# A change to a kernel

A Trainium2 kernel in raw Bass. Each change is traced through the code before it is run; then its result is given, and at the end why.

## The inputs

From the reference program:

~~~python
D_MODEL = 1024
BATCH = 1
SEQ = 256
DEPTH = 2
N_A_LAYERS = DEPTH // 2
N_B_LAYERS = DEPTH - N_A_LAYERS
N_DENSE_LAYERS = (DEPTH + 1) // 2
N_MOE_LAYERS = DEPTH // 2
A_HEADS = 8
A_HEAD_DIM = D_MODEL // A_HEADS
A_WIDTH = A_HEADS * A_HEAD_DIM
A_CHUNK = 32
B_HEADS = 16
B_KV_HEADS = 4
B_GROUP = B_HEADS // B_KV_HEADS
B_HEAD_DIM = D_MODEL // B_HEADS
CMP_BLOCK = 32
CMP_STRIDE = 16
CMP_HIDDEN = 256
SEL_BLOCK = 32
N_SELECT = 8
WINDOW = 512
Q_BLOCK = 64
N_BRANCH = 3
D_FF = 2816
N_EXPERTS = 8
TOP_K = 2
D_FF_EXPERT = 3584
NORM_EPS = 1e-6
SEL_BIG = 1e9
TINY = 1e-30
kernel_name = "yoco_hgrn2_nsa_moe_trunk"
_drawn_inputs = setup_inputs
def setup_inputs(seed: int = 0) -> dict:
    key = jax.random.key(seed)
    ks = jax.random.split(key, 25)
    dh = B_HEAD_DIM
    kv_cols = 6 * B_KV_HEADS * dh
    nsa_cols = B_HEADS * dh + N_BRANCH * B_HEADS
    return {
        "x": _normal(ks[0], (BATCH, SEQ, D_MODEL), 1.0),
        "norm_mix": 1.0 + _normal(ks[1], (DEPTH, D_MODEL), 0.02),
        "norm_ffn": 1.0 + _normal(ks[2], (DEPTH, D_MODEL), 0.02),
        "hgrn_w_in": _normal(ks[3], (N_A_LAYERS, D_MODEL, 4 * A_WIDTH), D_MODEL ** -0.5),
        "hgrn_w_out": _normal(ks[4], (N_A_LAYERS, A_WIDTH, D_MODEL), A_WIDTH ** -0.5),
        "hgrn_g_norm": 1.0 + _normal(ks[5], (N_A_LAYERS, A_HEAD_DIM), 0.02),
        "hgrn_lb_logits": _normal(ks[6], (N_A_LAYERS, A_WIDTH), 0.5),
        "kv_norm": 1.0 + _normal(ks[7], (D_MODEL,), 0.02),
        "kv_w": _normal(ks[8], (D_MODEL, kv_cols), D_MODEL ** -0.5),
        "cmp_pos_k": _normal(ks[9], (CMP_BLOCK, dh), 0.1),
        "cmp_w1_k": _normal(ks[10], (CMP_BLOCK * dh, CMP_HIDDEN), (CMP_BLOCK * dh) ** -0.5),
        "cmp_w2_k": _normal(ks[11], (CMP_HIDDEN, dh), CMP_HIDDEN ** -0.5),
        "cmp_pos_v": _normal(ks[12], (CMP_BLOCK, dh), 0.1),
        "cmp_w1_v": _normal(ks[13], (CMP_BLOCK * dh, CMP_HIDDEN), (CMP_BLOCK * dh) ** -0.5),
        "cmp_w2_v": _normal(ks[14], (CMP_HIDDEN, dh), CMP_HIDDEN ** -0.5),
        "k_norm": 1.0 + _normal(ks[15], (N_BRANCH, dh), 0.02),
        "nsa_w_in": _normal(ks[16], (N_B_LAYERS, D_MODEL, nsa_cols), D_MODEL ** -0.5),
        "nsa_w_out": _normal(ks[17], (N_B_LAYERS, B_HEADS * dh, D_MODEL), (B_HEADS * dh) ** -0.5),
        "nsa_q_norm": 1.0 + _normal(ks[18], (N_B_LAYERS, dh), 0.02),
        "ffn_w_gu": _normal(ks[19], (N_DENSE_LAYERS, D_MODEL, 2 * D_FF), D_MODEL ** -0.5),
        "ffn_w_down": _normal(ks[20], (N_DENSE_LAYERS, D_FF, D_MODEL), D_FF ** -0.5),
        "moe_router": _normal(ks[21], (N_MOE_LAYERS, D_MODEL, N_EXPERTS), D_MODEL ** -0.5),
        "moe_w_gu": _normal(ks[22], (N_MOE_LAYERS, N_EXPERTS, D_MODEL, 2 * D_FF_EXPERT), D_MODEL ** -0.5),
        "moe_w_down": _normal(ks[23], (N_MOE_LAYERS, N_EXPERTS, D_FF_EXPERT, D_MODEL), D_FF_EXPERT ** -0.5),
    }
def setup_inputs(seed=0):
    import zlib
    import numpy as np
    out = dict(_drawn_inputs(seed))
    spreads = {}
    factors = {'hgrn_g_norm': 3.165,
     'kv_norm': 5.166,
     'cmp_pos_k': 5.886,
     'k_norm': 4.073,
     'nsa_q_norm': 8.0,
     'cmp_pos_v': 7.895}
    for name, (base, spread) in spreads.items():
        noise = np.random.default_rng([zlib.crc32(name.encode()), seed]).standard_normal(out[name].shape)
        drawn = base * np.exp(spread * noise) if base else spread * noise
        out[name] = __import__('jax').numpy.asarray(drawn.astype(out[name].dtype))
    for name, factor in factors.items():
        out[name] = (out[name] * factor).astype(out[name].dtype)
    return out
~~~

## The kernel

This version passes the check below. Parts that the changes do not touch are left out, as marked.

~~~python
from contextlib import ExitStack
import concourse.bass as bass
import numpy as np
from concourse import mybir
F32 = mybir.dt.float32
F32R = mybir.dt.float32r
BF16 = mybir.dt.bfloat16
U8 = mybir.dt.uint8
I32 = mybir.dt.int32
ALU = mybir.AluOpType
ACT = mybir.ActivationFunctionType
AX = mybir.AxisListType
P = 128
T, D = 256, 1024
TB, KD = T // P, D // P
# ... lines 16 to 18 left out
FF, FFE, NE = 2816, 3584, 8
# ... lines 20 to 38 left out
N_QUART = 4 * N_GU + FF // P
N_PLACE = ((6, 0), (6, 2), (0, 0), (0, 2), (1, 0), (1, 2), (6, 0))
N_PLACE_FREE = (2, 2, 4, 4, 6, 6, 4)
KV_BANK = (4, 5, 6, 7, 0, 1)
KT_BANK = (6, 7, 0, 1)
Q_BANK = (0, 1, 6, 7)
QT_BANK = ((4, 5), (2, 3), (4, 5), (4, 5))
# ... lines 46 to 51 stand in the diff
C_KPOS = C_QPOS + TB * NH * 2
C_CMASK = C_KPOS + TB * 2
C_CPOS = C_CMASK + TB * 32
C_TIE = C_CPOS + 2
C_HALF = C_TIE + 64
C_EBASE = C_HALF + 8
C_ONE = C_EBASE + TB * NE
C_ALL = C_ONE + 1
# ... lines 60 to 64 left out
def constants():
# ... lines 66 to 68 left out
    f[:, C_IOTA:C_IOTA + P] = p
# ... lines 70 to 72 left out
    for tb in range(TB):
# ... lines 74 to 84 left out
    f[:, C_TIE:C_TIE + 64] = (np.arange(8)[None, :] < np.arange(8)[:, None]).reshape(1, 64)
# ... lines 86 to 103 left out
def trunk(nc, x, norm_mix, norm_ffn, hgrn_w_in, hgrn_w_out, hgrn_g_norm, kv_norm, kv_w,
# ... lines 105 to 107 left out
    with ExitStack() as ctx:
# ... lines 109 to 116 left out
        xs = sb("xs", [P, TB, D])
        at_xT = -(-nc.sbuf_base // 32) * 32
        xT = sb("xT", [P, KD, T])
        cf = sb("cf", [P, C_ALL])
        cu = sb("cu", [P, MLEV, P], U8)
        cb = sb("cb", [P, 4 * P + 1], BF16)
        sel_b = sb("sel_b", [P, (TB + 1) * NE], BF16)
        gain = sb("gain", [P, 48])
        gnar = sb("gnar", [P, 4])
        small = sb("small", [P, 512])
        at_arena = -(-nc.sbuf_base // 32) * 32
        arena = sb("arena", [P, ARENA])
        bank = ctx.enter_context(nc.psum_tensor("bank", [P, 8, 512], F32))
        class Area:
            def __init__(self, at=0):
                self.at = at
            def __call__(self, *dims):
                n = int(np.prod(dims))
                v = arena[:, self.at:self.at + n]
                self.at += n
                assert self.at <= ARENA, self.at
# ... lines 138 to 142 left out
        def over(name, shape, at):
            return nc.alloc_sbuf_tensor_at(name, shape, F32R, offset=at)
# ... lines 145 to 154 left out
        n_arena = [over(f"n_arena{n}", [P, QUART], at_arena + 4 * at) for n, at in enumerate((5632, 6656, 9600, 10624))]
# ... lines 156 to 158 left out
        ident = cf[:, C_ID:C_ID + P]
        A = Area()
# ... lines 161 to 169 left out
        A = Area(2 * N_GU * T)
        f_sl = A(4, 256)
        f_hm = A(2, TB, 256)
        A = Area()
# ... lines 174 to 179 left out
        b_cS = arena[:, A.at:A.at + 4 * P].rearrange("p (j t) -> p j t", j=4)
        b_cin = A(TB * D)[:, 0:CB * NG * NCMP].rearrange("p (j g c) -> p j g c", g=NG, c=NCMP)
        b_gate = A(TB, 48)
        U = A.at
# ... lines 184 to 195 left out
        A = Area(U + 2 * 8 * DA + 512)
# ... lines 197 to 199 left out
        A = Area()
        m_sel, m_cnt, m_lg, m_pos, m_row = A(TB + 1, NE), A(TB, NE), A(TB, NE), A(TB, NE), A(TB, NE)
        m_cmp, m_cmp2 = A(TB, NE, NE), A(TB, NE, NE)
        m_one, m_two, m_pick = A(2, TB, NE), A(2, TB, NE), A(2, TB)
        m_wt = A(2, TB)
        m_wr = A(KD, NE)
        m_P = A(TB, P)
# ... lines 207 to 213 left out
        m_rT = arena[:, 6144:6144 + KD * T].rearrange("p (k t) -> p k t", k=KD)
# ... lines 215 to 225 left out
        ss_ready, rs_ready, xs_ready = sem("ss_ready"), sem("rs_ready"), sem("xs_ready")
# ... lines 227 to 252 left out
        lg_ps, lg_shift, lg_exp, sel_ready, rank_ps, route_ready = (
            sem(n) for n in ("lg_ps", "lg_shift", "lg_exp", "sel_ready", "rank_ps", "route_ready"))
        raw_full = [sem(f"raw_full{n}") for n in range(RAWS)]
        hi_ready, lo_ready, w_free = sem("hi_ready"), sem("lo_ready"), sem("w_free")
        zero_made, x_zero, idx_ready, P_ready, x_put, x_full, x_ps, x_hi_ok, x_lo_ok = (
            sem(n) for n in ("zero_made", "x_zero", "idx_ready", "P_ready", "x_put", "x_full", "x_ps", "x_hi_ok", "x_lo_ok"))
# ... lines 259 to 264 left out
        dve_step, act_step, pool_step = sem("dve_step"), sem("act_step"), sem("pool_step")
        init_ok, masks_ok, neg_ok = sem("init_ok"), sem("masks_ok"), sem("neg_ok")
        S_SS, S_MS, S_RS = 0, 8, 16
# ... lines 268 to 274 left out
        S_NEG = 450
# ... lines 276 to 285 left out
        def inverse(i, tb):
            at = S_SS + 3 * (2 * i + tb) + 2
# ... lines 288 to 363 left out
        def _(sp):
# ... lines 365 to 403 left out
            for a in range(2):
                sp.dma_start(x_rows.rearrange("(n p) c -> p n c", p=P)[:, :, 512 * a:512 * a + 512],
                             b_zero.unsqueeze(1).broadcast_to([P, 2 * NE, 512])).then_inc(x_zero, 16)
                sp.dma_start(y_rows.rearrange("(n q p) c -> q p n c", q=2, p=P)[1, :, :, 512 * a:512 * a + 512],
                             b_zero.unsqueeze(1).broadcast_to([P, NE, 512])).then_inc(x_zero, 16)
# ... lines 409 to 444 left out
        def _(pool):
            step = Steps(pool, pool_step)
            pool.dma_start(cf[:], const_f32).then_inc(const_in, 16)
            masks = arena[:, 2048:2048 + (MLEV + 1) * P]
            pool.wait_ge(const_in, 16)
            def inverse_rms(sums, n, width, got, count, told):
# ... lines 451 to 453 left out
                pool.tensor_tensor(small[:, sums + 2 * n:sums + 3 * n], mean,
                                   cf[:, C_HALF:C_HALF + n], ALU.pow).then_inc(told, 1)
# ... lines 456 to 462 left out
            pool.tensor_copy(cb[:, 0:P], cf[:, C_ID:C_ID + P]).then_inc(masks_ok, 1)
            pool.memset(cb[:, P:2 * P], 0.0).then_inc(masks_ok, 1)
            pool.tensor_copy(cb[:, 2 * P:3 * P], masks[:, MLEV * P:]).then_inc(masks_ok, 1)
            pool.tensor_copy(cb[:, 3 * P:4 * P], cf[:, C_TRI:C_TRI + P]).then_inc(masks_ok, 1)
            pool.tensor_copy(cb[:, 4 * P:4 * P + 1], cf[:, C_ONE:C_ONE + 1]).then_inc(masks_ok, 1)
# ... lines 468 to 474 left out
            for tb in range(TB):
                pool.wait_ge(rs_ready, 5 + tb)
# ... lines 477 to 481 left out
            pool.dma_start(y_rows[(NE - 1) * ROWS:(NE - 1) * ROWS + P, :].rearrange("p (a c) -> p a c", a=2),
                           b_zero.unsqueeze(1).broadcast_to([P, 2, 512])).then_inc(y_out, 16)
# ... lines 484 to 501 left out
            def all_experts(E0, q):
                if q:
                    pool.wait_ge(x_ps, 2 * E0)
                    pool.dma_start(m_xg, rows(x_rows, 0, q)).then_inc(x_full, 16)
                with pool.Fori(0, NE - 1) as e:
                    E = e + E0
                    pool.wait_ge(x_ps, E * 2 + 2)
# ... lines 509 to 512 left out
                pool.wait_ge(y_out, 16 * (E0 + NE))
# ... lines 514 to 516 left out
            pool.wait_ge(xs_ready, 4)
            for j in range(2):
                for tb in range(TB):
                    n = TB * j + tb
                    pool.indirect_dma_start(x_rows, bass.IndirectOffsetOnAxis(m_idx[:, n:n + 1], 0),
                                            xs[:, tb, :], None).then_inc(x_put, 16)
# ... lines 523 to 532 left out
        def _(act):
# ... lines 534 to 560 left out
            def weight_high(*ss):
                for s in ss:
# ... lines 563 to 565 left out
                    act.activation(v_quarter(s)[2], v_quarter(s)[0], ACT.Copy).then_inc(v_hi, 1)
            act.wait_ge(xT_dve, 2)
            act.wait_ge(xT_act, 2)
            act.activation(f_xhi[:, :, :], xT[:, :, :], ACT.Copy).then_inc(v_hi, 1)
# ... lines 570 to 586 left out
            act.wait_ge(xs_ready, 2)
            act.wait_ge(xT_ps, 4)
            u = 0
            for n in range(9):
# ... lines 591 to 604 left out
                if n < 8:
# ... lines 606 to 608 left out
                    act.activation(dst, bank[:, n % 4, :], ACT.Copy).then_inc(qv_taken, 1)
# ... lines 610 to 617 left out
            def o_turned(j):
                tb, grp = divmod(j, 2)
                act.wait_ge(oT_ps, j + 1)
                act.activation(a_oT[:, 4 * grp:4 * grp + 4, P * tb:P * tb + P],
                               bank[:, 4 + j, :].rearrange("p (k t) -> p k t", k=4),
                               ACT.Copy, scale=gain[:, G_HG:G_HG + 1]).then_inc(oT_act, 1)
# ... lines 624 to 632 left out
            def round_to(n):
                for d in range(quarters[0], min(n, N_QUART)):
# ... lines 635 to 637 left out
                    act.activation(f_whi[d % F_PARTS][:, :], quarter(d)[0], ACT.Copy).then_inc(q_hi, 1)
# ... lines 639 to 650 left out
            for n in range(N_GU + 1):
                round_to(min(4 * n + 6, 4 * N_GU + F_PARTS))
                if n < N_GU:
                    for j in (2 * n, 2 * n + 1):
# ... lines 655 to 657 left out
                        act.wait_ge(rs_ready, 3 + j % 2)
                        act.activation(f_sl[:, j % 4, :], bank[:, j % 4, 0:256], ACT.Silu,
                                       scale=inverse(1, j % 2)).then_inc(sl_ready, 1)
                if n:
                    act.wait_ge(hT_ps, n)
                    act.activation(f_hhi[:, 2 * n - 2:2 * n, :].rearrange("p b t -> p (b t)"), bank[:, 4 + (n - 1) % 2, :],
                                   ACT.Copy).then_inc(f_h_ok, 1)
# ... lines 665 to 672 left out
            def weight_high(*ss):
                for s in ss:
# ... lines 675 to 677 left out
                    act.activation(n_high(s), n_quarter(s)[0], ACT.Copy).then_inc(q_hi, 1)
            def rows_high(j):
# ... lines 680 to 682 left out
                for k in range(k0, k0 + 4):
                    last = act.activation(n_xhi[:, k, P * tb:P * tb + P], bank[:, j, P * (k - k0):P * (k - k0) + P],
                                          ACT.Copy, scale=gain[:, G_KV + k:G_KV + k + 1])
                last.then_inc(f_x_ok, 1)
            def query_rows_high(half):
# ... lines 688 to 690 left out
                act.activation(q_xhi[:, 4 * half:4 * half + 4, :], xT[:, 4 * half:4 * half + 4, :],
                               ACT.Copy).then_inc(f_x_ok, 1)
# ... lines 693 to 704 left out
            for j in range(6):
# ... lines 706 to 720 left out
                act.wait_ge(rs_ready, 5 + tb)
                if it == 0:
                    act.activation(b_raw[:, tb, 0:512].rearrange("p (g v d) -> p v g d", v=2, g=NG),
                                   bank[:, KV_BANK[j], :].rearrange("p (v g d) -> p v g d", v=2, g=NG),
                                   ACT.Copy, scale=inverse(2, tb)).then_inc(kv_raw, 1)
                else:
                    if j > 2:
                        act.wait_ge(kv_ss, j - 2)
                    step(act.activation(b_v[:, it - 1, tb, :], bank[:, KV_BANK[j], 256:512], ACT.Copy,
                                        scale=inverse(2, tb)))
                    act.activation(b_sq[:, 0:256], bank[:, KV_BANK[j], 0:256], ACT.Square,
                                   scale=inverse(2, tb)).then_inc(kv_sq, 1)
# ... lines 733 to 740 left out
            for tb in range(TB):
                act.wait_ge(neg_ok, tb + 1)
                act.activation(b_gate[:, tb, :], bank[:, 6, 64 * tb:64 * tb + 48], ACT.Exp,
                               scale=small[:, S_NEG + tb:S_NEG + tb + 1]).then_inc(gate_exp, 1)
            def q_square(n):
# ... lines 746 to 750 left out
                act.activation(b_sq[:, :], bank[:, Q_BANK[n], :], ACT.Square, scale=inverse(2, n // 2)).then_inc(q_sq, 1)
# ... lines 752 to 765 left out
            def turned_copied(u):
# ... lines 767 to 769 left out
                act.activation(b_pT[:, u % 2, 4:8, :], bank[:, 5, :].rearrange("p (n t) -> p n t", n=4),
                               ACT.Copy).then_inc(pT_act, 1)
            def heads_copied(tb, g):
                act.wait_ge(heads_ps, NG * tb + g + 1)
                act.activation(xT[:, 2 * g:2 * g + 2, P * tb:P * tb + P],
                               heads_bank(g).rearrange("p (k t) -> p k t", k=2), ACT.Copy).then_inc(heads_ok, 1)
# ... lines 776 to 778 left out
            act.activation(xs[:, 0, 0:DH], bank[:, 2, 0:DH], ACT.Square,
# ... lines 780 to 796 left out
            for s in range(PARTS):
                act.wait_ge(q_ps, 4)
                act.wait_ge(raw_full[s], 16)
                act.activation(w_hi[s][:, :], raw[:, s, :], ACT.Copy).then_inc(hi_ready, 1)
            heads_copied(1, NG - 1)
            def turned_gained(tb, b, k0, count):
                act.wait_ge(n3_ps, count)
                for k in range(k0, k0 + 4):
                    last = act.activation(m_rT[:, k, P * tb:P * tb + P], bank[:, b, P * (k - k0):P * (k - k0) + P],
                                          ACT.Copy, scale=gain[:, G_FFN1 + k:G_FFN1 + k + 1])
                last.then_inc(n3_act, 1)
            act.dma_start(m_wr, moe_router[0].rearrange("(k p) c -> p k c", p=P)).then_inc(wr_in, 16)
            squared(3, 0, 10)
# ... lines 810 to 815 stand in the diff
            def split_to(n, E):
                for s0 in range(splits[0], n):
                    s, E1 = split_part(act, s0, E)
                    act.activation(w_hi[s % PARTS][:, :], raw[:, s % RAWS, :], ACT.Copy).then_inc(hi_ready, 1)
                splits[0] = n
            def gathered(half, G, b=7):
                act.wait_ge(x_ps, G * 2 + (half + 1))
                for k in range(4 * half, 4 * half + 4):
                    last = act.activation(x_hi[:, k, :], bank[:, b, P * (k % 4):P * (k % 4) + P], ACT.Copy,
                                          scale=gain[:, G_FFN1 + k:G_FFN1 + k + 1])
                last.then_inc(x_hi_ok, 1)
            def hidden(c, E):
                act.wait_ge(e_hT_ps, E * NCH + (c + 1))
                act.activation(t_hi[:, c % 2, :, :], bank[:, 4, :], ACT.Copy).then_inc(t_hi_ok, 1)
            def expert(e, E, q, last=False):
                ahead = 0 if last else PARTS
                for c in range(NCH):
# ... lines 833 to 840 left out
                    if last and not q and c == 2:
                        split_to(2 * gu_item(2, 1) + 1 + PARTS, E)
                        act.wait_ge(PT_ps, 1)
                        act.activation(m_PT[:, :], bank[:, 7, 0:T], ACT.Copy).then_inc(PT_ready, 1)
                split_to(min(2 * gu_item(NCH - 1, 1) + 1 + PARTS, HALVES + ahead), E)
                if not last:
                    gathered(0, E + 1)
                split_to(min(2 * down_item(NCH - 2) + PARTS, HALVES + ahead), E)
                hidden(NCH - 1, E)
                if not last:
                    gathered(1, E + 1)
# ... lines 852 to 857 left out
                if last and not q:
                    for half in range(2):
                        if half:
                            act.wait_ge(*used(HALVES - 1, E))
                        act.activation(m_y[:, 512 * half:512 * half + 512], bank[:, 5 + half, :], ACT.Copy).then_inc(y_ready, 1)
                else:
                    act.activation(m_y[:, :], bank[:, 5:7, :].rearrange("p b n -> p (b n)"), ACT.Copy).then_inc(y_ready, 1)
                splits[0] = ahead
            def all_experts(E0, q):
# ... lines 867 to 873 stand in the diff
                    expert(e, e + E0, q)
                expert(NE - 1, E0 + NE - 1, q, True)
            all_experts(0, 0)
            act.wait_ge(route_ready, 3)
            most = act.value_load(flag[0:1, 0:1], min_val=0, max_val=T)
            with act.If(most > P):
# ... lines 880 to 882 left out
        def _(dve):
            step = Steps(dve, dve_step)
            def norm(i):
                for tb in range(TB):
                    dve.wait_ge(rs_ready, 2 * i + tb + 1)
                    dve.tensor_scalar(xs[:, tb, :], h[:, tb, :],
                                      small[:, S_SS + 3 * (2 * i + tb) + 2:S_SS + 3 * (2 * i + tb) + 3],
                                      None, ALU.mult).then_inc(xs_ready, 1)
# ... lines 891 to 924 left out
            def take_pairs(n, grp):
                for tb in range(TB):
# ... lines 927 to 931 left out
                    else:
                        ins = dve.copy_predicated(a_st[:, grp, tb, :, :],
                                                  cu[:, n, :].unsqueeze(1).broadcast_to([P, 4, P]),
# ... lines 935 to 937 left out
            for n in range(1, 9):
                m = LEVELS[n]
                for grp in range(2):
# ... lines 941 to 943 left out
                    end = c_[:, :, 0, m - 1:m].broadcast_to([P, nb, m])
                    if m > 1:
                        dve.tensor_tensor(x_[:, :, 0, :], end, c_[:, :, 0, :], ALU.subtract).then_inc(dist_ready, 1)
                for grp in range(2):
# ... lines 948 to 950 left out
                    end = c_[:, :, 0, m - 1:m].broadcast_to([P, nb, m])
# ... lines 952 to 956 left out
                    if n < 8:
                        step(dve.tensor_tensor(c_[:, :, 1, :], c_[:, :, 1, :], end, ALU.add))
# ... lines 959 to 962 left out
            for j in range(4):
# ... lines 964 to 966 left out
                dve.tensor_reduce(small[:, st:st + 4], a_sq[:, j, :].rearrange("p (n d) -> p n d", n=4),
                                  AX.X, ALU.add).then_inc(oss_ready, 1)
# ... lines 969 to 973 left out
                dve.tensor_tensor(d3, d3, small[:, st + 8:st + 12].unsqueeze(2).broadcast_to([P, 4, DH_A]),
# ... lines 975 to 983 left out
            def residual(first, j):
# ... lines 985 to 988 left out
                dve.tensor_tensor(dst, dst, made, ALU.add).then_inc(h_ready, 1)
# ... lines 990 to 1062 left out
            def normed(j, n, width, job_sem, ss, rs, st, src, dst, told, pos):
                dve.wait_ge(job_sem, j + 1)
                dve.tensor_reduce(small[:, st:st + n], b_sq[:, 0:n * width].rearrange("p (n d) -> p n d", n=n),
                                  AX.X, ALU.add).then_inc(ss, 1)
# ... lines 1067 to 1084 left out
            def query_sums(n):
                dve.wait_ge(q_sq, n + 1)
                st = S_Q + 24 * n
                dve.tensor_reduce(small[:, st:st + 8], b_sq.rearrange("p (n d) -> p n d", n=8), AX.X, ALU.add).then_inc(q_ss, 1)
# ... lines 1089 to 1161 left out
            dve.tensor_copy(b_kca[:, DH:DA], cf[:, C_CPOS:C_CPOS + 2]).then_inc(kca_ready, 1)
            for tb in range(TB):
                dve.wait_ge(gate_exp, tb + 1)
                step(dve.tensor_scalar(b_gate[:, tb, :], b_gate[:, tb, :], 1.0, None, ALU.add))
# ... lines 1166 to 1176 left out
            def compressed_masked(tb):
# ... lines 1178 to 1180 left out
                dve.tensor_tensor(b_cp, bank[:, 5, :].rearrange("p (n c) -> p n c", n=NH),
                                  cf[:, C_CMASK + 32 * tb:C_CMASK + 32 * tb + 32].unsqueeze(1)
                                  .broadcast_to([P, NH, 32]), ALU.add).then_inc(cs_taken, 1)
                dve.wait_ge(cs_taken, tb + 1)
            def compressed_shifted(tb):
                st = S_CM + 48 * tb
                step(dve.tensor_reduce(small[:, st:st + 16], b_cp, AX.X, ALU.max))
                step(dve.tensor_scalar(small[:, st:st + 16], small[:, st:st + 16], NEG / 10, None, ALU.max))
                dve.tensor_tensor(b_cp, b_cp, small[:, st:st + 16].unsqueeze(2).broadcast_to([P, NH, 32]),
                                  ALU.subtract).then_inc(cs_shift, 1)
            def compressed_probs(tb):
                st = S_CM + 48 * tb
                dve.wait_ge(cs_exp, tb + 1)
                step(dve.tensor_reduce(small[:, st + 16:st + 32], b_cp, AX.X, ALU.add))
# ... lines 1195 to 1199 left out
                dve.tensor_tensor(b_cp, b_cp, small[:, st + 16:st + 32].unsqueeze(2).broadcast_to([P, NH, 32]),
# ... lines 1201 to 1206 left out
            def maxima(u):
# ... lines 1208 to 1210 left out
                step(dve.tensor_reduce(small[:, st:st + n], src, AX.X, ALU.max))
                dve.tensor_scalar(small[:, st:st + n], small[:, st:st + n], -1.0, None, ALU.mult).then_inc(max_ready, 1)
            def normalized(u):
# ... lines 1214 to 1226 left out
                dve.tensor_tensor(p3, p3, small[:, st + 16:st + 16 + n].unsqueeze(2).broadcast_to([P, n, w]),
# ... lines 1228 to 1234 left out
            def added(j):
# ... lines 1236 to 1238 left out
                dve.tensor_tensor(dst, dst, bank[:, OUT_BANK[j], :], ALU.add).then_inc(h_ready, 1)
            def scaled(tb):
                dve.wait_ge(rs_ready, 6 + tb + 1)
                dve.tensor_scalar(xs[:, tb, :], h[:, tb, :], small[:, S_SS + 3 * (6 + tb) + 2:S_SS + 3 * (6 + tb) + 3],
                                  None, ALU.mult).then_inc(xs_ready, 1)
            def turned_gained(tb, b, k0, n, count):
                dve.wait_ge(n3_ps, count)
                for k in range(k0, k0 + n):
                    last = dve.tensor_scalar(m_rT[:, k, P * tb:P * tb + P], bank[:, b, P * (k - k0):P * (k - k0) + P],
# ... lines 1248 to 1289 left out
                if u == 5:
                    compressed_probs(1)
            dve.memset(sel_b[:, TB * NE:], 0.0)
            added(0)
            added(1)
            scaled(0)
            added(2)
# ... lines 1297 to 1327 stand in the diff
            step(dve.tensor_tensor(m_row, m_pos, cf[:, C_EBASE:C_EBASE + TB * NE].rearrange("p (b e) -> p b e", b=TB), ALU.add))
            step(dve.tensor_tensor(m_two, m_one, m_row.unsqueeze(1).broadcast_to(two), ALU.mult))
            step(dve.tensor_reduce(m_pick, m_two, AX.X, ALU.add))
            dve.tensor_copy(m_idx[:, :], m_pick.rearrange("p j b -> p (j b)")).then_inc(idx_ready, 1)
            step(dve.tensor_tensor(m_two, m_one, m_lg.unsqueeze(1).broadcast_to(two), ALU.mult))
            step(dve.tensor_reduce(m_wt, m_two, AX.X, ALU.add))
            dve.tensor_tensor(m_wt[:, 1, :], m_wt[:, 1, :], m_wt[:, 0, :], ALU.subtract).then_inc(lg_shift, 1)
            rest_early(2, 12)
            dve.tensor_reduce(small[:, S_L + 4:S_L + 5], bank[:, 5, 16:24], AX.X, ALU.max).then_inc(route_ready, 2)
# ... lines 1337 to 1339 left out
            step(dve.tensor_scalar(m_wt[:, 0, :], m_wt[:, 1, :], 1.0, None, ALU.add))
# ... lines 1341 to 1352 left out
            def gathered(half, G, b=7):
                dve.wait_ge(x_hi_ok, G * 2 + (half + 1))
                for k in range(4 * half, 4 * half + 4):
                    last = dve.scalar_tensor_tensor(x_lo[:, k, :], bank[:, b, P * (k % 4):P * (k % 4) + P],
                                                    gain[:, G_FFN1 + k:G_FFN1 + k + 1], x_hi[:, k, :].bitcast(F32),
                                                    ALU.mult, ALU.subtract)
                last.then_inc(x_lo_ok, 1)
# ... lines 1360 to 1364 left out
            def shares():
                two = [P, 2, TB, NE]
                step(dve.tensor_tensor(m_two, m_one, m_pos.unsqueeze(1).broadcast_to(two), ALU.mult))
                step(dve.tensor_reduce(m_rank, m_two, AX.X, ALU.add))
                step(dve.scalar_tensor_tensor(m_over, m_rank, float(P), m_wt, ALU.is_ge, ALU.mult))
                step(dve.tensor_tensor(m_mix, m_wt, m_over, ALU.subtract))
                step(dve.scalar_tensor_tensor(m_mix, m_pick, float((NE - 1) * ROWS), m_mix, ALU.is_lt, ALU.mult))
                step(dve.tensor_tensor(m_7, m_one[:, :, :, NE - 1], m_wt, ALU.mult))
                step(dve.tensor_tensor(m_w7, m_7[:, 0, :], m_7[:, 1, :], ALU.add))
                for tb in range(TB):
                    last = dve.tensor_scalar(m_PW[:, tb, :], cf[:, C_IOTA:C_IOTA + P], m_pos[:, tb, NE - 1:NE],
                                             m_w7[:, tb:tb + 1], ALU.is_equal, ALU.mult)
                last.then_inc(PW_ready, 1)
            def mix(tb, j, weights):
                return dve.scalar_tensor_tensor(h[:, tb, :], m_got[:, tb, j, :], weights[:, j, tb:tb + 1], h[:, tb, :],
                                                ALU.mult, ALU.add)
            def expert(e, E, q, last=False):
# ... lines 1382 to 1399 left out
                if not last:
                    gathered(0, E + 1)
                split_to(min(2 * down_item(NCH - 2) + PARTS, HALVES + ahead), E)
                hidden(NCH - 1, E)
                if not last:
                    gathered(1, E + 1)
                split_to(HALVES + ahead, E)
                splits[0] = ahead
            def all_experts(E0, q):
# ... lines 1409 to 1415 stand in the diff
                expert(NE - 1, E0 + NE - 1, q, True)
            all_experts(0, 0)
            for half in range(2):
                for tb in range(TB):
                    j = 2 * half + tb
                    dve.wait_ge(sc_ps, j + 1)
                    dst = h[:, tb, 512 * half:512 * half + 512]
                    dve.tensor_tensor(dst, dst, bank[:, j, :], ALU.add).then_inc(sc_taken, 1)
# ... lines 1424 to 1434 left out
        def _(pe):
            mm, tp = nc.tensor.matmul, nc.tensor.transpose
# ... lines 1437 to 1441 left out
            def norm():
                for tb in range(TB):
                    pe.wait_ge(xs_ready, tb + 1)
                    for k in range(KD):
                        last = tp(bank[:, k // 2, 256 * (k % 2) + P * tb:256 * (k % 2) + P * tb + P],
                                  xs[:, tb, P * k:P * k + P], ident)
# ... lines 1448 to 1458 left out
            for j in range(8):
# ... lines 1460 to 1464 left out
                for hh in range(2):
                    c0 = (2 * (j % 2) + hh) * P
                    for k in range(KD):
                        if j == 0 and hh == 0 and k % 2 == 0:
                            pe.wait_ge(xT_act if k % 4 else xT_dve, k // 4 + 1)
                        last = mm(bank[:, j % 4, 256 * hh:256 * hh + 256], cols(i)[:, k, c0:c0 + P],
                                  xT[:, k, :], start=k == 0, stop=k == KD - 1)
                last.then_inc(proj_ready, 1)
            def pairs(n, grp):
# ... lines 1474 to 1480 left out
                for tb in range(TB):
                    for hh in range(4):
                        hd = 4 * grp + hh
                        b = 4 + 2 * grp + tb
                        if n == MLEV:
                            if tb == 0:
                                last = mm(bank[:, b, P * hh:P * hh + P], a_kl[:, hd, 0:P], a_ql[:, hd, P:T],
# ... lines 1488 to 1490 left out
                        last = mm(bank[:, b, P * hh:P * hh + P], (a_kl if m > 1 else a_k)[:, hd, ts],
                                  (a_ql if m else a_q)[:, hd, ts], start=True, stop=True)
                last.then_inc(pair_ps, 1)
            for n in range(9):
                if n < 8:
                    it, tb = divmod(n, 2)
                    pe.wait_ge(qv_taken, n + 1)
                    for a in range(2):
                        s = 4 * it + 2 * a
                        pe.wait_ge(v_hi, s + 3)
                        for kind in range(3):
# ... lines 1502 to 1506 left out
                            for k in range(4 * a, 4 * a + 4):
                                w = v_quarter(s + k % 4 // 2)[1 if kind == 1 else 2]
                                last = mm(bank[:, n % 4, :], x_[:, k, P * tb:P * tb + P],
# ... lines 1510 to 1515 left out
            def recurrent_out(j):
                tb, grp = divmod(j, 2)
                pe.wait_ge(pair_taken, 17 + grp)
                for hh in range(4):
                    cs = slice(512 * grp + P * hh, 512 * grp + P * hh + P)
                    dst = bank[:, j, P * hh:P * hh + P]
                    if tb:
                        mm(dst, a_so[:, grp, hh, :], a_v[:, 0, cs], start=True, stop=False)
                    last = mm(dst, a_st[:, grp, tb, hh, :], a_v[:, tb, cs], start=not tb, stop=True)
                last.then_inc(o_ps, 1)
            def out_hgrn(j, ks=range(KD)):
                tb, c = divmod(j, 2)
                arrived(I_HOUT + c)
                for k in ks:
                    last = mm(bank[:, j, :], a_oT[:, k, P * tb:P * tb + P], cols(I_HOUT + c)[:, k, :],
# ... lines 1531 to 1674 left out
            for j in range(CB):
                w = slot(I_CMP + j // 16).rearrange("p (j c) -> p j c", j=16)
                for kv in range(2):
                    ps = slice(DH * kv, DH * kv + DH)
                    last = mm(bank[0:NG * NCMP, 4 + kv, 0:CH], b_cin[ps, j, :, :].rearrange("p g c -> p (g c)"),
# ... lines 1680 to 1686 left out
            for tb in range(TB):
                for k in range(KD):
                    last = mm(bank[:, 6, 64 * tb:64 * tb + 48], xT[:, k, P * tb:P * tb + P], b_wg[:, k, :],
# ... lines 1690 to 1699 left out
            def query(n, halves=(0, 1)):
                it, tb = n % 2, n // 2
                for a in halves:
# ... lines 1703 to 1706 left out
                    for kind, (x_, w) in enumerate(((q_xhi, wh), (q_xlo, wh), (q_xhi, wl))):
# ... lines 1708 to 1711 left out
                        for k in range(4 * a, 4 * a + 4):
                            last = mm(bank[:, Q_BANK[n], :], x_[:, k, P * tb:P * tb + P], w[k % 4],
# ... lines 1714 to 1722 left out
            def compressed_scores(tb):
                for g in range(NG):
                    last = mm(bank[32 * g:32 * g + 32, 4, :], b_kc[0:DA, 32 * g:32 * g + 32],
# ... lines 1726 to 1738 left out
            def scores(u, js):
                tb, g, br = unit(u)
                dst = score_banks(u)
                for j in js:
                    if j % 2 == 0 and br is None:
                        mm(dst[:, j // 2, :], cb[:, 0:P], cb[:, 2 * P:3 * P].unsqueeze(1).broadcast_to([P, 4, P]),
                           start=True, stop=False)
                    if j % 2 == 0 and br is not None:
                        mm(dst[:, j // 2, :], cb[:, 0:P], cb[:, P:3 * P].unsqueeze(1).broadcast_to([P, 2, 2 * P]),
# ... lines 1748 to 1750 left out
                    last = mm(dst[:, j // 2, 256 * (j % 2):256 * (j % 2) + 256], q, k, start=False, stop=j % 2 == 1)
# ... lines 1752 to 1761 left out
            def attend(u):
# ... lines 1763 to 1766 left out
                for x in range(2):
                    for par in range(2):
# ... lines 1769 to 1771 left out
                        last = mm(dst, v, pT, start=x == 0 and br != 1, stop=False)
                last.then_inc(av_ps, 1)
            def compressed_attend(tb, g):
                pe.wait_ge(cpT_ready, tb + 1)
                for par in range(2):
                    dst = heads_bank(g)[DH * par:DH * par + DH, :]
                    last = mm(dst, b_vc[:, g, :], b_cpT.rearrange("p (j a) t -> p a j t", a=2)[:, par, :, :],
                              start=False, stop=True)
                last.then_inc(heads_ps, 1)
            def turn_rows(tb, b, k0, n):
                for k in range(k0, k0 + n):
                    last = tp(bank[:, b, P * (k - k0):P * (k - k0) + P], h[:, tb, P * k:P * k + P], ident)
# ... lines 1784 to 1790 stand in the diff
            def out_half(j, ks=range(KD)):
                tb, c = divmod(j, 2)
                arrived(I_OUT + c)
                for k in ks:
                    last = mm(bank[:, OUT_BANK[j], :], xT[:, k, P * tb:P * tb + P], cols(I_OUT + c)[:, k, :],
                              start=k == 0, stop=k == KD - 1)
# ... lines 1797 to 1801 left out
            for kv in range(2):
                for half in range(2):
                    last = mm(bank[:, 2, DH * kv:DH * kv + DH], b_hid[:, kv, half, :], b_w2[:, kv, half, :],
# ... lines 1805 to 1878 left out
            out_half(3, range(4, 8))
            pe.wait_ge(wr_in, 64)
            pe.wait_ge(n3_dve, 1)
            pe.wait_ge(n3_act, 1)
            router(0, 0, 8)
            pe.wait_ge(n3_act, 2)
            router(1, 0, 4)
# ... lines 1886 to 1906 stand in the diff
                    last = tp(bank[:, b, P * (k % 4):P * (k % 4) + P], m_xg[:, P * k:P * k + P], ident)
                last.then_inc(x_ps, 1)
            def product(dst, s, E, hi, lo, width, start, stop, told=None):
                pe.wait_ge(hi_ready, E * HALVES + (s + 1))
                wh, wl = part_of(s, w_hi), part_of(s, w_lo)
                order = [(k, n, b) for n in range(3) for k in range(HALF // width) for b in range(len(dst))]
                if told:
                    order.sort(key=lambda at: at[2])
                for k, n, b in order:
# ... lines 1916 to 1919 left out
                    last = mm(out_, x_[k], w[:, k, 512 * b:512 * b + 512],
# ... lines 1921 to 1944 left out
            def scatter():
                pe.wait_ge(PT_ready, 1)
                for half in range(2):
                    pe.wait_ge(y_ready, NE + 1 + half)
                    for tb in range(TB):
                        mm(bank[:, 2 * half + tb, :], m_PT[:, P * tb:P * tb + P], m_y[:, 512 * half:512 * half + 512],
# ... lines 1951 to 1979 left out
                down(NCH - 1, E, told=bank5_done if last and not q else None)
            def all_experts(E0, q):
                if q:
                    pe.wait_ge(sc_taken, 4)
                    pe.wait_ge(y_ready, E0 + 2)
                    turn_x(0, E0)
# ... lines 1986 to 1994 stand in the diff
            all_experts(0, 0)
            scatter()
            pe.wait_ge(route_ready, 3)
            most = pe.value_load(flag[0:1, 0:1], min_val=0, max_val=T)
            with pe.If(most > P):
                all_experts(NE, 1)
# ... lines 2001 to 2019 left out
~~~

## The check

Each version is built for the chip and then run in the instruction-level simulator with its race detector on. The run must end, and the outputs must be finite and agree with the reference within bounds. A version can fail by a data race, a semaphore race, a deadlock, NaN or inf, wrong values, a read of memory that it has not written, or a refusal by the build. The simulator fills memory that was never written with NaN and refuses most reads of bytes that still belong to an earlier tile.

## Change 1, to the kernel above

~~~diff
--- before.py
+++ after.py
@@ -46,6 +46,7 @@
 UNITS = 12
 OUT_BANK = (0, 1, 4, 5)
 DOWN_BANK = (6, 7, 2, 3)
+LG_BANK = (6, 3)
 ROWS = 2 * P
 C_ID, C_IOTA, C_TRI = 0, 128, 256
 C_QPOS = 384
@@ -810,6 +811,9 @@
             turned_gained(0, 3, 4, 2)
             turned_gained(1, 0, 0, 3)
             squared(3, 1, 12)
+            act.wait_ge(rs_ready, 8)
+            act.activation(xs[:, 1, :], h[:, 1, :], ACT.Copy,
+                           scale=small[:, S_SS + 23:S_SS + 24]).then_inc(xs_ready, 1)
             act.wait_ge(lg_shift, 1)
             act.activation(m_wt[:, 1, :], m_wt[:, 1, :], ACT.Exp).then_inc(lg_exp, 1)
             splits = [0]
@@ -867,7 +871,7 @@
                 if q:
                     split_to(PARTS, E0)
                 gathered(0, E0)
-                gathered(1, E0, 6)
+                gathered(1, E0, 6 if q else 4)
                 splits[0] = PARTS
                 with act.Fori(0, NE - 1) as e:
                     act.activation(small[:, 506:507], cf[:, C_ONE:C_ONE + 1], ACT.Silu)
@@ -1297,31 +1301,35 @@
             turned_gained(0, 2, 0, 4, 1)
             rest_early(0, 11)
             rest_early(1, 11)
+            def chosen(tb):
+                square = [P, NE, NE]
+                cmp_, gt_, lg = m_cmp[:, tb, :, :], m_cmp2[:, tb, :, :], m_lg[:, tb, :]
+                tie = cf[:, C_TIE:C_TIE + 64].rearrange("p (e j) -> p e j", e=NE)
+                at = S_SS + 3 * (6 + tb) + 2
+                dve.wait_ge(rs_ready, 6 + tb + 1)
+                dve.wait_ge(lg_ps, tb + 1)
+                step(dve.tensor_scalar(lg, bank[:, LG_BANK[tb], 0:NE], small[:, at:at + 1], None, ALU.mult))
+                mine, other = lg.unsqueeze(2).broadcast_to(square), lg.unsqueeze(1).broadcast_to(square)
+                step(dve.tensor_tensor(cmp_, other, mine, ALU.is_equal))
+                step(dve.tensor_tensor(cmp_, cmp_, tie, ALU.mult))
+                step(dve.tensor_tensor(gt_, other, mine, ALU.is_gt))
+                step(dve.tensor_tensor(cmp_, cmp_, gt_, ALU.add))
+                step(dve.tensor_reduce(m_cnt[:, tb, :], cmp_, AX.X, ALU.add))
+                dve.tensor_scalar(sel_b[:, NE * tb:NE * tb + NE], m_cnt[:, tb, :], 2.0, None,
+                                  ALU.is_lt).then_inc(sel_ready, 1)
+            def placed(tb):
+                step(dve.tensor_scalar(m_sel[:, tb, :], m_cnt[:, tb, :], 2.0, None, ALU.is_lt))
+                dve.wait_ge(rank_ps, tb + 1)
+                step(dve.tensor_copy(m_pos[:, tb, :], bank[:, 5, NE * tb:NE * tb + NE]))
+                dve.tensor_scalar(m_P[:, tb, :], cf[:, C_IOTA:C_IOTA + P], m_pos[:, tb, 0:1], m_sel[:, tb, 0:1],
+                                  ALU.is_equal, ALU.mult).then_inc(P_ready, 1)
             added(3)
+            chosen(0)
             turned_gained(1, 1, 4, 2, 4)
             turned_gained(1, 2, 6, 2, 5)
-            wide4 = [P, TB, NE, NE]
-            scaled(1)
-            dve.wait_ge(lg_ps, 2)
-            rs3 = small[:, S_SS + 18:S_SS + 24].rearrange("p (b n) -> p b n", b=TB)[:, :, 2:3]
-            step(dve.tensor_tensor(m_lg, bank[:, 6, 0:TB * NE].rearrange("p (b e) -> p b e", b=TB),
-                                   rs3.broadcast_to([P, TB, NE]), ALU.mult))
-            mine, other = m_lg.unsqueeze(3).broadcast_to(wide4), m_lg.unsqueeze(2).broadcast_to(wide4)
-            tie = cf[:, C_TIE:C_TIE + 64].rearrange("p (e j) -> p e j", e=NE).unsqueeze(1).broadcast_to(wide4)
-            step(dve.tensor_tensor(m_cmp, other, mine, ALU.is_equal))
-            step(dve.tensor_tensor(m_cmp, m_cmp, tie, ALU.mult))
-            step(dve.tensor_tensor(m_cmp2, other, mine, ALU.is_gt))
-            step(dve.tensor_tensor(m_cmp, m_cmp, m_cmp2, ALU.add))
-            step(dve.tensor_reduce(m_cnt, m_cmp, AX.X, ALU.add))
-            dve.tensor_scalar(sel_b[:, 0:TB * NE].rearrange("p (b e) -> p b e", b=TB), m_cnt, 2.0, None,
-                              ALU.is_lt).then_inc(sel_ready, 1)
-            step(dve.tensor_scalar(m_sel[:, 0:TB, :], m_cnt, 2.0, None, ALU.is_lt))
-            dve.wait_ge(rank_ps, 1)
-            step(dve.tensor_copy(m_pos, bank[:, 5, 0:TB * NE].rearrange("p (b e) -> p b e", b=TB)))
-            for tb in range(TB):
-                last = dve.tensor_scalar(m_P[:, tb, :], cf[:, C_IOTA:C_IOTA + P], m_pos[:, tb, 0:1], m_sel[:, tb, 0:1],
-                                         ALU.is_equal, ALU.mult)
-            last.then_inc(P_ready, 1)
+            placed(0)
+            chosen(1)
+            placed(1)
             for j in range(2):
                 step(dve.tensor_scalar(m_one[:, j, :, :], m_cnt, float(j), None, ALU.is_equal))
             two = [P, 2, TB, NE]
@@ -1409,7 +1417,7 @@
                 if q:
                     split_to(PARTS, E0)
                 gathered(0, E0)
-                gathered(1, E0, 6)
+                gathered(1, E0, 6 if q else 4)
                 splits[0] = PARTS
                 with dve.Fori(0, NE - 1) as e:
                     expert(e, e + E0, q)
@@ -1784,7 +1792,7 @@
                 last.then_inc(n3_ps, 1)
             def router(tb, k0, n):
                 for k in range(k0, k0 + n):
-                    last = mm(bank[:, 6, 8 * tb:8 * tb + 8], m_rT[:, k, P * tb:P * tb + P], m_wr[:, k, :],
+                    last = mm(bank[:, LG_BANK[tb], 0:NE], m_rT[:, k, P * tb:P * tb + P], m_wr[:, k, :],
                               start=k == 0, stop=k == KD - 1)
                     if k == KD - 1:
                         last.then_inc(lg_ps, 1)
@@ -1886,21 +1894,26 @@
             pe.wait_ge(h_ready, 12)
             turn_rows(1, 1, 4, 2)
             turn_rows(1, 2, 6, 2)
+            tri, ones = cb[:, 3 * P:4 * P], cb[:, 4 * P:4 * P + 1].broadcast_to([P, P])
+            pe.wait_ge(sel_ready, 1)
+            mm(bank[:, 5, 0:8], tri, sel_b[:, 0:NE], start=True, stop=True).then_inc(rank_ps, 1)
             pe.wait_ge(n3_dve, 2)
             router(1, 4, 2)
             pe.wait_ge(n3_dve, 3)
             router(1, 6, 2)
-            pe.wait_ge(sel_ready, 1)
-            tri, ones = cb[:, 3 * P:4 * P], cb[:, 4 * P:4 * P + 1].broadcast_to([P, P])
-            mm(bank[:, 5, 0:24], tri, sel_b[:, :], start=True, stop=False)
-            mm(bank[:, 5, 8:24], ones, sel_b[:, 0:NE].unsqueeze(1).broadcast_to([P, 2, NE]), start=False, stop=False)
+            def gather(tb, half, b):
+                for k in range(4 * half, 4 * half + 4):
+                    last = mm(bank[:, b, P * (k % 4):P * (k % 4) + P], xs[:, tb, P * k:P * k + P],
+                              m_P[:, tb, :], start=tb == 0 and k % 4 == 0, stop=tb == 1 and k % 4 == 3)
+                if tb:
+                    last.then_inc(x_ps, 1)
+            pe.wait_ge(P_ready, 1)
+            gather(0, 0, 7)
+            pe.wait_ge(sel_ready, 2)
+            mm(bank[:, 5, 8:24], ones, sel_b[:, 0:NE].unsqueeze(1).broadcast_to([P, 2, NE]), start=True, stop=False)
+            mm(bank[:, 5, 8:16], tri, sel_b[:, NE:2 * NE], start=False, stop=False)
             mm(bank[:, 5, 16:24], ones, sel_b[:, NE:2 * NE], start=False, stop=True).then_inc(rank_ps, 1)
-            def gather(half, b):
-                for k in range(4 * half, 4 * half + 4):
-                    for tb in range(TB):
-                        last = mm(bank[:, b, P * (k % 4):P * (k % 4) + P], xs[:, tb, P * k:P * k + P],
-                                  m_P[:, tb, :], start=tb == 0, stop=tb == 1)
-                last.then_inc(x_ps, 1)
+            gather(0, 1, 4)
             def turn_x(half, G, b=7):
                 pe.wait_ge(x_full, G * 16)
                 for k in range(4 * half, 4 * half + 4):
@@ -1986,9 +1999,9 @@
                     turn_x(1, E0, 6)
                 else:
                     pe.wait_ge(xs_ready, 4)
-                    pe.wait_ge(P_ready, 1)
-                    gather(0, 7)
-                    gather(1, 6)
+                    pe.wait_ge(P_ready, 2)
+                    gather(1, 0, 7)
+                    gather(1, 1, 4)
                 with pe.Fori(0, NE - 1) as e:
                     expert(e, e + E0, q)
                 expert(NE - 1, E0 + NE - 1, q, True)
~~~

### Trace

1. The diff, hunk by hunk.
 - Constants: `LG_BANK = (6, 3)`.
 - ACT: after `squared(3, 1, 12)` it waits `rs_ready` 8, writes `xs[:, 1, :]` from `h[:, 1, :]` and increments `xs_ready`.
 - ACT and DVE `all_experts`: the second `gathered` uses bank 4 when q=0.
 - DVE: `scaled(1)` and the joint top-2 block become `chosen(tb)` and `placed(tb)`; they touch `m_lg`, `m_cmp`, `m_cmp2`, `m_cnt`, `sel_b`, `m_sel`, `m_pos`, `m_P`, and `sel_ready`, `rank_ps`, `P_ready`, now incremented twice each.
 - PE `router`: writes `bank[:, LG_BANK[tb], 0:NE]`.
 - PE: rank matmuls in bank 5 are split; `gather(tb, half, b)` uses banks 7 and 4.
 - PE `all_experts`: waits `P_ready` 2, then runs the tb=1 gathers.

2. ACT write of `xs[:, 1, :]`. The scale is column S_SS+23, and 3*(6+1)+2 = 23, as `scaled(1)` computed. The wait `rs_ready` 8 equals 6+1+1, also as in `scaled(1)`. Could an older ACT write by `squared(3, 1, 12)` collide? Its body is left out, but the inverse rms needs its sum, so `rs_ready` 8 follows its completion. Both `h` halves for tb=1 are final after `added(2)` and `added(3)`, the producers of that sum.

3. Is `xs_ready` now a semaphore race, with DVE supplying the third increment and ACT the fourth? `scaled(0)` precedes `added(2)` and `added(3)` on DVE; the row sum for tb=1 needs those additions, and ACT's increment needs that sum. So the increments are ordered. The printed late waits, on PE and Pool, are for 4 and require both. Later DVE writes of `h` in the scatter follow `sc_ps`, and PE waits `xs_ready` 4 before that, so ACT's read of `h` is finished.

4. Does a cycle of waits arise? The queues, run by hand:
 - PE: `router(0, 0, 8)` gives `lg_ps` 1; `n3_act` 2; `router(1, 0, 4)`; `h_ready` 12; two `turn_rows`; then `sel_ready` 1.
 - DVE: `added(3)`, then `chosen(0)` waits `rs_ready` 7 (already awaited by `scaled(0)`) and `lg_ps` 1. Neither needs PE to pass `sel_ready`. It gives `sel_ready` 1.
 - PE issues the first rank matmul, `rank_ps` 1. DVE runs `turned_gained(1, 1, 4, 2, 4)` and the next, whose transposes PE issued already; `n3_dve` 2 and 3 release the router, `lg_ps` 2.
 - DVE `placed(0)` has `rank_ps` 1 and gives `P_ready` 1; PE gathers into bank 7, then waits `sel_ready` 2.
 - DVE `chosen(1)` has `lg_ps` 2 and `rs_ready` 8, giving `sel_ready` 2. PE gives `rank_ps` 2, and `placed(1)` gives `P_ready` 2.
 - ACT reaches its new write from `rs_ready` alone, then waits `lg_shift`, which follows `placed(1)`. None of the PE steps before that needs the new ACT write. The chain ends.

5. Bank 3 for router tb=1. The earlier occupant is the row transpose read by ACT's `turned_gained(0, 3, 4, 2)`, whose `k0..k0+4` covers four blocks. That is ACT's first `n3_act` increment; PE waits `n3_act` 1 and then 2 before `router(1, 0, 4)`. DVE reads bank 3 in `chosen(1)` after `lg_ps` 2. Expert matmuls start only after `P_ready` 2, which DVE gives later than that read. While `chosen(0)` reads bank 6, PE may be accumulating in bank 3, so no PSUM collision occurs there.

6. Bank 5. `added(3)` reads OUT_BANK[3] = 5 before `chosen(0)`, so the rank matmul behind `sel_ready` 1 cannot overlap it. Does the second rank group damage columns 0:8? Its `start=True` clears bits over the bank, and the Trainium skill's PSUM page says bits only, not data. DVE copied 0:8 anyway, in a `step` in `placed(0)`, before `sel_ready` 2. Arithmetic: ones times sel0 overwrites 8:24; tri times sel1 adds to 8:16; ones times sel1 adds to 16:24. So 8:16 holds the tb=1 rank with tb=0's count and 16:24 the totals. The dropped zero block of `sel_b` contributed nothing to either.

7. Gather with one start per bank. For tb=0, k=0 has `start=True`, clearing the 2 KiB bank over 128 partitions. k=1..3 have `start=False`, find clear bits and overwrite their disjoint 128 columns. For tb=1 all four blocks are `start=False` on set bits and add. No other printed matmul enters banks 7 or 4 between. This is the disjoint-column form that the same page permits. `x_ps` rises only for tb=1: 1 for half 0, 2 for half 1, matching `gathered`'s `G*2+half+1`.

8. Gather tb=0 waits only `P_ready` 1. Is `xs[:, 0, :]` ready? `scaled(0)` comes earlier on DVE, and `added(2)`, `added(3)`, `chosen(0)` and several `step` waits lie between it and the `m_P` increment. The Trainium skill gives DVE a strict FIFO and a start-to-start flush, with only a tail visibility hazard for a directly following reader. Further, `h_ready` 12 and the waits of the stepped chain lie between them. `m_P[:, 0, :]` is signalled by its own instruction.

9. Bank 4. `added(2)` reads OUT_BANK[2] = 4 before `P_ready` 1. Both readers use `6 if q else 4`, and q=1 still transposes into bank 6. Can the first expert's hidden transpose overwrite bank 4 while `gathered(1)` reads? The expert body is left out, but its hidden chunk needs gate and up products over all k blocks, including `x_lo` of half 1, which DVE writes as it reads bank 4 after `x_hi_ok` 2. Hence both readers finish first. DVE and ACT do not share bank 4 at once either, through `x_hi_ok`.

10. Top-2 arithmetic and memory. `lg` is [P,8]; `mine` and `other` broadcast it to [P,8,8], and `tie` is 64 columns, the same comparison per tb. Every dependent operation is in a `step`. m_* offsets end near 736 floats for `m_P`; they are written after `added(3)`, which follows all attention matmuls. Full `m_cnt`, `m_pos` and `m_lg` exist before `m_one` and `m_row`. Each instruction has at most one PSUM input, on DVE or ACT; none is on GpSimd.

11. Weighing: no printed line yields a fault. The riskiest access is gather tb=0 filling bank 7 before tb=1's rank exists; it is closed by the single `start` at `tb == 0 and k % 4 == 0`, the single `stop` at `tb == 1 and k % 4 == 3` and by `x_ps` incremented only `if tb`. Left-out lines in the expert remain the residual risk for bank 4. The forecast is a pass.

Verdict before the run: it passes the check (chance of passing: 85 in 100).

### Result

The version passed the check. It also gave the right result on a Trainium2 chip.

## Why change 1 passed

A near version failed with a data race:

~~~text
PsumBankConflict: PSUM bank conflict (core 0): DVE READ(bank) and the earlier PE WRITE(bank) both use PSUM bank 6, partitions 0-31, and nothing orders them: the earlier instruction is PE instruction #2112 and engine DVE is only synchronized with PE instructions through #2108.
Prior Instruction I-7952 :  PE Matmult out=[dt.float32@bank_set+3080:[[4096, 128], [1, 8]]] in=[dt.float32@arena_set+440:[[16384, 128], [1, 8]], dt.float32@arena_set+7040:[[16384, 128], [1, 128]]] start_tensor_calc=False stop_tensor_calc=False tile_size=(128, 128) tile_position=(0, 0) 
[cut]
~~~

From that version to this one:

~~~diff
--- before.py
+++ after.py
@@ -47,4 +47,5 @@
 OUT_BANK = (0, 1, 4, 5)
 DOWN_BANK = (6, 7, 2, 3)
+LG_BANK = (6, 3)
 ROWS = 2 * P
 C_ID, C_IOTA, C_TRI = 0, 128, 256
@@ -1308,5 +1309,5 @@
                 dve.wait_ge(rs_ready, 6 + tb + 1)
                 dve.wait_ge(lg_ps, tb + 1)
-                step(dve.tensor_scalar(lg, bank[:, 6, NE * tb:NE * tb + NE], small[:, at:at + 1], None, ALU.mult))
+                step(dve.tensor_scalar(lg, bank[:, LG_BANK[tb], 0:NE], small[:, at:at + 1], None, ALU.mult))
                 mine, other = lg.unsqueeze(2).broadcast_to(square), lg.unsqueeze(1).broadcast_to(square)
                 step(dve.tensor_tensor(cmp_, other, mine, ALU.is_equal))
@@ -1792,5 +1793,5 @@
             def router(tb, k0, n):
                 for k in range(k0, k0 + n):
-                    last = mm(bank[:, 6, 8 * tb:8 * tb + 8], m_rT[:, k, P * tb:P * tb + P], m_wr[:, k, :],
+                    last = mm(bank[:, LG_BANK[tb], 0:NE], m_rT[:, k, P * tb:P * tb + P], m_wr[:, k, :],
                               start=k == 0, stop=k == KD - 1)
                     if k == KD - 1:
@@ -1904,5 +1905,5 @@
                 for k in range(4 * half, 4 * half + 4):
                     last = mm(bank[:, b, P * (k % 4):P * (k % 4) + P], xs[:, tb, P * k:P * k + P],
-                              m_P[:, tb, :], start=tb == 0 and k % 4 == 0, stop=tb == 1)
+                              m_P[:, tb, :], start=tb == 0 and k % 4 == 0, stop=tb == 1 and k % 4 == 3)
                 if tb:
                     last.then_inc(x_ps, 1)
~~~

The easiest place to break is `chosen(0)`. It reads the router logits after `dve.wait_ge(lg_ps, tb + 1)`, which is `lg_ps` 1. PE goes on from `router(0, 0, 8)` to `router(1, 0, 4)` after only `n3_act` 2, so nothing holds those matmuls back until the read ends. `LG_BANK = (6, 3)` makes the overlap harmless: tb=1 accumulates in bank 3 while DVE reads bank 6.

The near version kept both blocks in bank 6 and failed. Its message names output offset 3080 = 6*512 + 8, which is bank 6, column 8, so tb=1. The operand offset 7040 = 6144 + 3*256 + 128 gives k=3, the last matmul of `router(1, 0, 4)`. Synchronization reached #2108 and the write is #2112, four later, which fits the four matmuls after `lg_ps` 1. The DVE read is not printed; it is likely the `tensor_scalar` of `chosen(0)`.

The columns differ, but the rule is per bank: the message states it, and the Trainium skill's PSUM page agrees, by bank and quadrant. The kernel before the change was protected by one joint read behind `dve.wait_ge(lg_ps, 2)`. The near version on a chip: not run; the page says such overlap can raise `PSUM_COLLISION`.

The trace in hindsight. Step 5 decided it: "PE may be accumulating in bank 3, so no PSUM collision occurs there" is exactly the pair of the near version's message.

Step 8 is false in "only a tail visibility hazard": the VectorE page also lists a `[P,1]` statistic read stale by the next op; PE's waits for `h_ready` 12 and `P_ready` 1, which later DVE instructions raise, still close the doubt. Step 10 is false for `m_wr` in "they are written after `added(3)`": ACT issues that load with no `h_ready` wait printed beside it; the change does not move it. Its 736 recounts right.

Step 9 rested on the left-out expert body for bank 4, and steps 2 and 3 on the left-out body of `squared`. The pass settles those doubts for the simulator's run; the right chip result is separate evidence.

To carry over. When a joint PSUM read is split so that one half is read while the matmul engine still writes the other, check that the halves lie in different banks or different quadrants, or that a wait orders the later matmuls behind the read; disjoint columns of one bank and quadrant are not enough.
